# Multi-layer forward pass: attention, routed experts, latent attention, recurrent unit, gated feed-forward

A Trainium2 kernel in raw Bass, and a series of changes to it. Each change is traced through the code, then its result is given.

The sync engine streams every weight matrix as numbered units through six `raw` slots. The scalar engine rounds each unit into `whi`, the vector engine puts the remainder into `wlo`, each with three slots, and the tensor engine forms three products per pair in `triple`. The semaphores `raw_landed`, `hi_ready`, `lo_ready` and `unit_used` count units and order these four engines, while `ahead(u)` lets the splitting run up to unit `u + HL - 1`. Experts and feed-forward layers run as hardware loops of six units per trip, with `load_gated` forming the source addresses from the loop index. Activations are split the same way into `xh` and `xl`, and the recurrent layer passes `lr`, `li` and `lxc` between the scalar and vector engines under the `lru_` semaphores.

## The inputs

The reference program's inputs, by name, type and shape:

~~~text
x: float32 [1, 256, 1024]
g_mix: float32 [1, 1024]
w_in: float32 [1, 1024, 7936]
sinks: float32 [1, 16]
w_br_dil: float32 [1, 512, 1024]
w_br_swa: float32 [1, 1024, 1024]
w_out: float32 [1, 1024, 1024]
g_ffn: float32 [1, 1024]
w_group: float32 [1, 1024, 4]
b_group: float32 [1, 4]
w_router: float32 [1, 1024, 32]
b_router: float32 [1, 32]
w_e_gate: float32 [1, 32, 1024, 512]
w_e_up: float32 [1, 32, 1024, 512]
w_e_down: float32 [1, 32, 512, 1024]
g_final: float32 [1024]
mem_2: float32 [1, 256, 1024]
positions_2: int32 [1, 256]
ev_norm_2: float32 [1, 1024]
ev_w_in_2: float32 [1, 1024, 928]
ev_pool_w_2: float32 [1, 4, 128, 128]
ev_pool_scale_2: float32 [1, 512]
ev_q_norm_2: float32 [1, 256]
ev_w_q_up_2: float32 [1, 256, 768]
ev_kv_norm_2: float32 [1, 128]
ev_w_kv_up_2: float32 [1, 128, 1024]
ev_w_out_2: float32 [1, 1024, 1024]
od_norm_2: float32 [1, 1024]
od_w_in_2: float32 [1, 1024, 2048]
od_conv_w_2: float32 [1, 4, 1024]
od_conv_b_2: float32 [1, 1024]
od_w_rgate_2: float32 [1, 4, 256, 256]
od_b_rgate_2: float32 [1, 1024]
od_w_igate_2: float32 [1, 4, 256, 256]
od_b_igate_2: float32 [1, 1024]
od_lambda_2: float32 [1, 1024]
od_w_out_2: float32 [1, 1024, 1024]
xa_norm_x_2: float32 [2, 1024]
xa_norm_mem_2: float32 [2, 1024]
xa_w_q_2: float32 [2, 1024, 1024]
xa_w_kv_2: float32 [2, 1024, 2048]
xa_w_o_2: float32 [2, 1024, 1024]
ffn_norm_2: float32 [2, 1024]
ffn_w_gate_up_2: float32 [2, 1024, 5632]
ffn_w_down_2: float32 [2, 2816, 1024]
final_norm_2: float32 [1024]
~~~

## The kernel

This version passes the check below. Parts that the changes do not touch are left out, as marked.

~~~python
from contextlib import ExitStack
import numpy as np
import concourse.bass as bass
from concourse import mybir
F32 = mybir.dt.float32
F32R = mybir.dt.float32r
I32 = mybir.dt.int32
ALU = mybir.AluOpType
ACT = mybir.ActivationFunctionType
AX = mybir.AxisListType
P = 128
T = 256
D = 1024
DC = D // P
HD = 64
GROUPS = ((128, 1), (512, 4), (2048, 16))
DIL_HEADS = 8
SWA_HEADS = 16
SWA_WINDOW = 128
N_EXP, N_GRP, D_EXP = 32, 4, 512
D_FF = 2816
MLA_H, NOPE, ROPE, QK = 8, 64, 32, 96
XA_H, XA_HD = 4, 256
EPS = 1e-6
LRU_C = 8.0
FAR = -1e30
RAW = 6
HL = 3
UNIT = 2048
VECS = {}
# ... lines 31 to 36 left out
NV = _at
def shape_constants():
# ... lines 39 to 45 left out
    pats.append(np.where((back >= 0) & (back <= SWA_WINDOW - 1), back, 1e30))
    first = np.concatenate([*pats, np.eye(P),
                            np.broadcast_to(np.arange(N_GRP, 0, -1), (P, N_GRP)),
                            np.broadcast_to(np.arange(N_EXP, 0, -1), (P, N_EXP))], 1).astype(np.float32)
# ... lines 50 to 62 left out
    second = np.concatenate([causal, swap, put.reshape(P, -1), freq,
                             np.broadcast_to(cnt.reshape(1, -1), (P, 4 * T))], 1).astype(np.float32)
    return first, second
def slopes(n):
    return (2.0 ** (-8.0 * np.arange(1, n + 1) / n)).astype(np.float32)
def build(nc, t, out):
    with ExitStack() as ctx:
        def sb(name, shape, dt=F32):
            return ctx.enter_context(nc.sbuf_tensor(name, shape, dt))
        def sem(name):
            return ctx.enter_context(nc.semaphore(name))
# ... lines 74 to 89 left out
        ps = ctx.enter_context(nc.psum_tensor("ps", [P, 8, 512], F32))
# ... lines 91 to 96 left out
        def vcol(name, c):
            a = VECS[name][0] + c
            return vec[:, a:a + 1]
        def area(at, *shape):
            n = int(np.prod(shape))
            v = arena[:, at:at + n]
            if len(shape) == 2:
                v = v.rearrange("p (a b) -> p a b", a=shape[0])
            elif len(shape) == 3:
                v = v.rearrange("p (a b c) -> p a b c", a=shape[0], b=shape[1])
            return v
        def chunks(at, n):
            return area(at, n, T)
        qd, kd = chunks(0, 12), chunks(12 * T, 12)
        vd = area(24 * T, 2, 1536)
# ... lines 112 to 149 left out
        units = []
        def kview(w):
            return w.rearrange("(k p) n -> p k n", p=P)
        def cut(w, kc, step, n=None):
            v = kview(w)
            n = n or w.shape[-1]
            first = len(units)
            for a in range(0, n, step):
                b = min(a + step, n)
                units.append((v[:, :, a:b], kc, b - a))
            return range(first, len(units))
        u_in = cut(t["w_in"][0], DC, 256)
        u_br = []
        wd_, ws_ = kview(t["w_br_dil"][0]), kview(t["w_br_swa"][0])
        for a in range(0, D, 256):
            u_br.append(len(units))
# ... lines 166 to 173 left out
        def second_attention(l):
            um = cut(t["xa_w_kv_2"][l], DC, 256)
            uq = cut(t["xa_w_q_2"][l], DC, 256)
            uo = cut(t["xa_w_o_2"][l], DC, 256)
            return um, uq, uo
        def gated_ffn(l):
            at = (len(units), D_FF // 256)
            for j in range(3 * (D_FF // 256)):
                units.append(None)
            return at
        u_ev = cut(t["ev_w_in_2"][0], DC, 256)
        u_pool = len(units)
        units.append((t["ev_pool_w_2"][0].rearrange("g p n -> p g n"), 4, P))
        u_qup = len(units)
        units.append((kview(t["ev_w_q_up_2"][0]), 2, 768))
        u_kvup = len(units)
        units.append((kview(t["ev_w_kv_up_2"][0]), 1, 1024))
        u_evo = cut(t["ev_w_out_2"][0], DC, 256)
        u_xa = [second_attention(0)]
        ffn = [gated_ffn(0)]
        u_od = cut(t["od_w_in_2"][0], DC, 256)
        u_rg = len(units)
        for w in ("od_w_rgate_2", "od_w_igate_2"):
            units.append((t[w][0].rearrange("h (k p) n -> p (h k) n", p=P), DC, 256))
# ... lines 198 to 201 left out
        def wview(buf, u, kc, n):
            return buf[u % HL][:, 0:kc * n].rearrange("p (k n) -> p k n", k=kc)
        def usize(u):
            return units[u][1] * units[u][2] if units[u] else UNIT
        def score_bank(step, g):
            at = g * T if len(step["scores"]) == 3 else g * 512
            return ps[:, at // 512, at % 512:at % 512 + step["nk"]]
        def attention(kind, l=0):
            steps = []
# ... lines 211 to 249 left out
                            pv.append((HD * i, 0, [(mv[:, kt, h * HD:(h + 1) * HD], i, kt) for kt in range(qt + 1)]))
                        steps.append(dict(nk=nk, qt=qt, scores=sc, bias="causal", merged=False, sink=None,
                                          scale=float(QK) ** -0.5, pv=pv, last=qt == 1, y=[my[:, c, :]]))
            else:
                for h in range(XA_H):
                    for qt in range(2):
                        sc = [[(xq[:, 2 * h + k, qt * P:qt * P + P], xk[:, 2 * h + k, :]) for k in range(2)]]
                        pv = [(0, k, [(xv[:, kt, (2 * h + k) * P:(2 * h + k + 1) * P], 0, kt) for kt in range(2)])
                              for k in range(2)]
                        steps.append(dict(nk=T, qt=qt, scores=sc, bias=None, merged=False, sink=None,
                                          scale=float(XA_HD) ** -0.5, pv=pv, last=qt == 1,
                                          y=[xq[:, 2 * h, :], xq[:, 2 * h + 1, :]]))
            return steps
        lat = chunks(25 * T, 3)
        kr = area(28 * T, T)
        cosr, sinr = area(29 * T, T), area(30 * T, T)
        pooled = [area(8 * T + 1088 * b, 4, 16 + T) for b in range(3)]
        ypool = chunks(21 * T, 4)
        mk, mv = chunks(8 * T, 8), area(16 * T, 2, 512)
        mq, my = chunks(31 * T, 8), chunks(39 * T, 4)
        xq, xk, xv = chunks(8 * T, 8), chunks(16 * T, 8), area(24 * T, 2, 1024)
        lgate, lxb, lxc = chunks(8 * T, 8), area(16 * T, 8, T + 4), chunks(25 * T, 8)
        lr, li, lrc = chunks(33 * T, 8), chunks(41 * T, 8), chunks(54 * T, 8)
        reset, lsm = area(49 * T, T), area(50 * T, 10, 8)
        kswap = rstd[:, :].rearrange("p (a b) -> p a b", a=1)
        S = [scr[:, b * 768:(b + 1) * 768].rearrange("p (g k) -> p g k", g=3) for b in range(2)]
        PT = scr[:, 1536:2304].rearrange("p (b q) -> p b q", q=P)
        hbuf = scr[:, 0:2048].rearrange("p (c t) -> p c t", c=8)
        sil = [scr[:, 0:512], scr[:, 512:1024]]
        hid = [scr[:, 1024:1536], scr[:, 1536:2048]]
        ang = hbuf[:, 0:6, :]
        steps_a = attention("dil") + attention("swa")
        steps_m = attention("mla")
        steps_x = attention("xa")
        block = ctx.enter_context(nc.Block())
        @block.sync
        def _(sp):
            sp.dma_start(x[:], kview(t["xT"])).then_inc(x_landed, 16)
            sp.dma_start(vec[:], t["vecs"]).then_inc(consts_landed, 16)
            def load(u, src, base=None, i=None):
                if i is not None:
                    sp.wait_ge(lo_ready, i * 6 + (u - RAW + 1))
                elif u >= RAW:
                    sp.wait_ge(lo_ready, u - RAW + 1)
                kc, n = src.shape[1], src.shape[2]
                sp.dma_start(raw[u % RAW][:, 0:kc * n].rearrange("p (k n) -> p k n", k=kc),
                             src).then_inc(raw_landed[u % RAW], 16)
            def load_gated(p0, n, g, uu, d):
                load(p0, g(0, 0))
                load(p0 + 1, uu(0, 0))
                with sp.Fori(0, (n - 1) // 2) as i:
                    load(p0 + 2, g(i, 1), i=i)
                    load(p0 + 3, uu(i, 1), i=i)
                    load(p0 + 4, d(i, 0), i=i)
                    load(p0 + 5, g(i, 2), i=i)
                    load(p0 + 6, uu(i, 2), i=i)
                    load(p0 + 7, d(i, 1), i=i)
                if n % 2 == 0:
                    load(p0 + 3 * n - 4, g(n // 2 - 1, 1))
                    load(p0 + 3 * n - 3, uu(n // 2 - 1, 1))
                    load(p0 + 3 * n - 2, d(n // 2 - 1, 0))
                    load(p0 + 3 * n - 1, d(n // 2 - 1, 1))
                else:
                    load(p0 + 3 * n - 1, d(n // 2, 0))
            wg = t["w_e_gate"][0].rearrange("e (k p) n -> e p k n", p=P)
            wu = t["w_e_up"][0].rearrange("e (k p) n -> e p k n", p=P)
            wdn = t["w_e_down"][0].rearrange("e (h k p) n -> (e h) p k n", p=P, h=2)
            def expert_cols(w):
                return lambda i, c: w[i + c // 2][:, :, (c % 2) * 256:(c % 2) * 256 + 256]
            def expert_rows(i, c):
                return wdn[i * 2 + c]
            def ffn_cols(l, half):
                w = t["ffn_w_gate_up_2"][l][:, half * D_FF:(half + 1) * D_FF]
                first = kview(w[:, 0:256])
                rest = w[:, 256:].rearrange("(k p) (j b n) -> b j p k n", p=P, b=2, n=256)
                return lambda i, c: rest[c - 1][i] if c else first
            def ffn_rows(l):
                w = t["ffn_w_down_2"][l]
                pairs = w[0:D_FF - 256].rearrange("(j b k p) n -> b j p k n", p=P, k=2, b=2)
                last = kview(w[D_FF - 256:])
                return lambda i, c: last if isinstance(i, int) else pairs[c][i]
            u = 0
            while u < len(units):
                if u == moe[0]:
                    load_gated(u, moe[1], expert_cols(wg), expert_cols(wu), expert_rows)
                    u += 3 * moe[1]
                elif u in (ffn[0][0], ffn[1][0]):
                    l = 0 if u == ffn[0][0] else 1
                    load_gated(u, ffn[l][1], ffn_cols(l, 0), ffn_cols(l, 1), ffn_rows(l))
                    u += 3 * ffn[l][1]
                else:
                    load(u, units[u][0])
                    u += 1
                if u == RAW:
                    sp.dma_start(c1[:], t["const1"]).then_inc(consts_landed, 16)
                    sp.dma_start(rows[:, 0:16], t["sinks"].partition_broadcast(P)).then_inc(consts_landed, 16)
                    sp.dma_start(rows[:, 16:52], t["b_route"].partition_broadcast(P)).then_inc(consts_landed, 16)
            sp.wait_ge(result, 1)
            sp.dma_start(out.rearrange("(c p) t -> p c t", p=P), hbuf).then_inc(out_landed, 16)
            sp.wait_ge(out_landed, 16)
        @block.tensor
        def _(pe):
            st = dict(lin=0, norm=0, step=0, xl=0, y=0)
            def weights_in(u, i=None):
                add = 0 if i is None else i * 6
                pe.wait_ge(hi_ready, add + u + 1)
                pe.wait_ge(lo_ready, add + u + 1)
            def triple(o, parts, first=True, last=True, group=True):
                mm = None
                for a, (wh, wl, h, l) in enumerate(parts):
                    mm = nc.tensor.matmul(o, wh, h, start=first and a == 0, stop=False, skip_group_check=not group)
                    nc.tensor.matmul(o, wh, l, start=False, stop=False, skip_group_check=not group)
                    mm = nc.tensor.matmul(o, wl, h, start=False, stop=last and a == len(parts) - 1,
                                          skip_group_check=not group)
                return mm
            def lin_bank():
                m = st["lin"]
                st["lin"] += 1
                if m >= 2:
                    pe.wait_ge(lin_evac[m % 2], m // 2)
                return ps[:, 6 + m % 2, :].rearrange("p (c t) -> p c t", c=2)
            def feature_unit(u, hsrc=None, lsrc=None, k0=0):
                hsrc, lsrc = hsrc or xh, lsrc or xl
                _, kc, n = units[u]
                weights_in(u)
                o = lin_bank()
                wh, wl = wview(whi, u, kc, n), wview(wlo, u, kc, n)
                for b in range(-(-n // P)):
                    w = min(P, n - b * P)
                    mm = triple(o[0:w, b, :], [(wh[:, k, b * P:b * P + w], wl[:, k, b * P:b * P + w],
                                                hsrc[:, k0 + k, :], lsrc[:, k0 + k, :]) for k in range(kc)])
                mm.then_inc(unit_used, 1)
# ... lines 382 to 394 left out
            def norm(c, split=True):
                pe.wait_ge(sq_ready, st["norm"] + 1)
                for k in range(c):
                    mm = nc.tensor.matmul(ps[:, 5, 0:T], ones[:], hbuf[:, k, :], start=k == 0, stop=k == c - 1)
                mm.then_inc(ss_ready, 1)
                st["norm"] += 1
                if split:
                    split_in()
            def split_in():
                st["xl"] += 1
                pe.wait_ge(xl_ready, st["xl"])
            def all_out():
                for b in range(2):
                    pe.wait_ge(lin_evac[b], (st["lin"] + 1 - b) // 2)
            def score(s, step):
                if s >= 1:
                    pe.wait_ge(att_biased, s)
                for g, pairs in enumerate(step["scores"]):
                    o = score_bank(step, g)
                    for a, (q, k) in enumerate(pairs):
                        mm = nc.tensor.matmul(o, q, k, start=a == 0, stop=a == len(pairs) - 1)
                mm.then_inc(att_scored, 1)
            def turn(s, step):
                pe.wait_ge(att_probs, s + 1)
                if s >= 1:
                    pe.wait_ge(att_pt, s)
                b = 0
                for g in range(len(step["scores"])):
                    for kt in range(step["nk"] // P):
                        mm = nc.tensor.transpose(ps[:, 2 + b // 4, (b % 4) * P:(b % 4) * P + P],
                                                 S[s % 2][:, g, kt * P:kt * P + P], ident)
                        b += 1
                mm.then_inc(att_turned, 1)
            def mix(s, step, y):
                pe.wait_ge(att_pt, s + 1)
                if y >= 1 and step.get("opens"):
                    pe.wait_ge(att_out, y)
                per = step["nk"] // P
                for lo, k, pv in step["pv"]:
                    for a, (v, g, kt) in enumerate(pv):
                        w = v.shape[1]
                        mm = nc.tensor.matmul(ps[lo:lo + w, 4, k * T + step["qt"] * P:k * T + step["qt"] * P + P],
                                              v, PT[:, g * per + kt, :], start=a == 0, stop=a == len(pv) - 1)
                mm.then_inc(att_mixed, 1)
            def attend(steps, between=None):
                base = st["step"]
                score(base, steps[0])
                for a, step in enumerate(steps):
# ... lines 443 to 445 left out
                    if between:
                        between(a)
                    turn(s, step)
                    step["opens"] = a == 0 or steps[a - 1]["last"]
                    mix(s, step, st["y"])
# ... lines 451 to 453 left out
            def gated(p0, n, trio):
                def gu(u, j, jj, i=None):
                    for w, bank in ((u, 4 + (2 * j) % 4), (u + 1, 5 + (2 * j) % 4)):
                        weights_in(w, i)
                        if w == u and jj is not None:
                            pe.wait_ge(hid_ready, jj)
                        wh, wl = wview(whi, w, DC, T), wview(wlo, w, DC, T)
                        for b in range(2):
                            mm = triple(ps[:, bank, b * T:(b + 1) * T],
                                        [(wh[:, k, b * P:b * P + P], wl[:, k, b * P:b * P + P], xh[:, k, :],
                                          xl[:, k, :]) for k in range(DC)])
                        mm.then_inc(unit_used, 1)
                def down(u, j, jj, i=None, first=False, last=False):
                    weights_in(u, i)
                    pe.wait_ge(al_ready, jj)
                    wh, wl = wview(whi, u, 2, D), wview(wlo, u, 2, D)
                    for c in range(DC):
                        mm = triple(ps[:, c // 2, (c % 2) * T:(c % 2 + 1) * T],
                                    [(wh[:, k, c * P:c * P + P], wl[:, k, c * P:c * P + P],
                                      ah[:, 2 * (j % 2) + k, :], al[:, 2 * (j % 2) + k, :]) for k in range(2)],
                                    first=first and c % 2 == 0, last=last, group=False)
                    mm.then_inc(unit_used, 1)
                gu(p0, 0, None)
                gu(p0 + 2, 1, None)
                down(p0 + 4, 0, trio + 1, first=True)
                body = (n - 2) // 2
                with pe.Fori(0, body) as i:
                    gu(p0 + 5, 2, i * 2 + (trio + 1), i)
                    down(p0 + 7, 1, i * 2 + (trio + 2), i)
# ... lines 483 to 516 left out
            def gates_between(a):
                if a % 4 == 0:
                    feature_unit(u_in[23 + a // 4])
# ... lines 520 to 621 left out
            for a in range(2):
                u = u_rg + a
                weights_in(u)
                wh, wl = wview(whi, u, DC, 256), wview(wlo, u, DC, 256)
# ... lines 626 to 640 left out
        def _(act):
            st = dict(hi=0, lin=0, step=0, split=0, norm=0)
            def hi(u, i=None):
                act.wait_ge(raw_landed[u % RAW], (0 if i is None else i * 16) + 16 * (u // RAW + 1))
                if i is not None or u >= HL:
                    act.wait_ge(unit_used, (0 if i is None else i * 6) + (u - HL + 1))
                n = usize(u)
                nc.scalar.activation(whi[u % HL][:, 0:n], raw[u % RAW][:, 0:n], ACT.Copy).then_inc(hi_ready, 1)
            def ahead(u):
                while st["hi"] < min(u + HL, len(units)):
                    hi(st["hi"])
                    st["hi"] += 1
            def split_high(src, dst, used=None):
                st["split"] += 1
                act.wait_ge(h_ready, st["split"])
                if used is not None:
                    act.wait_ge(unit_used, used)
                nc.scalar.activation(dst, src, ACT.Copy).then_inc(xh_ready, 1)
            def norm(c, split=True):
                st["norm"] += 1
                act.wait_ge(ms_ready, st["norm"])
                nc.scalar.activation(rstd[:], rstd[:], ACT.Sqrt).then_inc(rstd_ready, 1)
                if split:
                    split_high(hbuf[:, 0:c, :], xh[:, 0:c, :])
            def evac(u, m, dst, func=ACT.Copy):
                act.wait_ge(unit_used, u + 1)
                nc.scalar.activation(dst, ps[:, 6 + m % 2, :].rearrange("p (c t) -> p c t", c=2),
                                     func).then_inc(lin_evac[m % 2], 1)
            def stage(us, dst=None):
                for a, u in enumerate(us):
                    ahead(u)
                    if dst and st["lin"] % 2 == 0:
                        evac(u, st["lin"], dst(a))
                    st["lin"] += 1
# ... lines 675 to 692 left out
            def copy_turned(s, step):
                act.wait_ge(att_turned, s + 1)
                if s >= 1:
                    act.wait_ge(att_mixed, s)
                n = len(step["scores"]) * step["nk"] // P
                last = nc.scalar.activation(PT[:, 0:min(n, 4), :],
                                            ps[:, 2, 0:min(n, 4) * P].rearrange("p (b q) -> p b q", q=P), ACT.Copy)
                if n > 4:
                    last = nc.scalar.activation(PT[:, 4:n, :],
                                                ps[:, 3, 0:(n - 4) * P].rearrange("p (b q) -> p b q", q=P), ACT.Copy)
                last.then_inc(att_pt, 1)
            def attend(steps, between=None):
                base = st["step"]
                exps(base, steps[0])
                for a, step in enumerate(steps):
                    if a + 1 < len(steps):
                        exps(base + a + 1, steps[a + 1])
                    copy_turned(base + a, step)
                    if between:
                        between(a)
                st["step"] += len(steps)
            def gated(p0, n, trio):
                def gate(u, j, free, i=None):
                    act.wait_ge(unit_used, (0 if i is None else i * 6) + (u + 2))
                    if free is not None:
                        act.wait_ge(hid_ready, free)
                    nc.scalar.activation(sil[j % 2], ps[:, 4 + (2 * j) % 4, :], ACT.Silu).then_inc(silu_done, 1)
                def high(j, ready, used=None, i=None):
                    act.wait_ge(hid_ready, ready)
                    if used is not None:
                        act.wait_ge(unit_used, (0 if i is None else i * 6) + used)
                    nc.scalar.activation(ah[:, 2 * (j % 2):2 * (j % 2) + 2, :],
                                         hid[j % 2].rearrange("p (c t) -> p c t", c=2), ACT.Copy).then_inc(ah_ready, 1)
                ahead(p0)
                gate(p0, 0, None)
                hi(p0 + 3)
# ... lines 729 to 734 left out
                body = (n - 2) // 2
                with act.Fori(0, body) as i:
                    for j in (2, 3):
                        u = p0 + 3 * j - 1
# ... lines 739 to 752 left out
            norm(8)
            stage(u_in[0:6], lambda a: qd[:, 2 * a:2 * a + 2, :])
            stage(u_in[6:12], lambda a: kd[:, 2 * a:2 * a + 2, :])
            stage(u_in[12:18], lambda a: vd[:, :, a * 256:(a + 1) * 256])
            stage(u_in[18:22], lambda a: qs[:, 2 * a:2 * a + 2, :])
            stage(u_in[22:23])
            def gates_out(a):
                k = a // 4
                if a % 4 == 3:
                    u = u_in[23 + k]
                    ahead(u)
                    evac(u, st["lin"], sg[:, 2 * k:2 * k + 2, :], ACT.Sigmoid)
                    st["lin"] += 1
# ... lines 766 to 785 left out
            split_high(ypool, ah[:])
            ahead(u_pool)
            norm(2)
            ahead(u_qup)
            act.wait_ge(angles, 1)
            nc.scalar.activation(sinr[0:QK, :], sinr[0:QK, :], ACT.Sin)
            nc.scalar.activation(cosr[0:QK, :], cosr[0:QK, :], ACT.Sin).then_inc(trig, 1)
            norm(1)
            ahead(u_kvup)
            attend(steps_m)
            split_high(ypool, xh[:, 0:4, :], u_kvup + 1)
            split_high(my, xh[:, 4:8, :])
            stage(u_evo)
            def cross(l):
                norm(8)
                stage(u_xa[l][0][0:4], lambda a: xk[:, 2 * a:2 * a + 2, :])
                stage(u_xa[l][0][4:8], lambda a: xv[:, :, a * 256:(a + 1) * 256])
                norm(8)
                stage(u_xa[l][1], lambda a: xq[:, 2 * a:2 * a + 2, :])
                attend(steps_x)
                split_high(xq, xh[:], u_xa[l][1][-1] + 1)
                stage(u_xa[l][2])
# ... lines 808 to 814 left out
            split_high(lxc, xh[:], u_od[-1] + 1)
            ahead(u_rg)
            act.wait_ge(unit_used, u_rg + 1)
            for c in range(DC):
                last = nc.scalar.activation(lr[:, c, :], ps[:, c // 2, (c % 2) * T:(c % 2 + 1) * T], ACT.Sigmoid,
                                            bias=vcol("b_r", c))
            last.then_inc(lru_r, 1)
            ahead(u_rg + 1)
            act.wait_ge(unit_used, u_rg + 2)
            for c in range(DC):
                last = nc.scalar.activation(li[:, c, :], ps[:, 4 + c // 2, (c % 2) * T:(c % 2 + 1) * T], ACT.Sigmoid,
# ... lines 826 to 834 left out
            nc.scalar.activation(lxc, lr, ACT.Sqrt).then_inc(lru_root, 1)
            split_high(lgate, xh[:], u_rg + 2)
            stage(u_odo)
            cross(1)
# ... lines 839 to 842 left out
        def _(dve):
            st = dict(lo=0, lin=0, step=0, split=0, norm=0, chain=0, y=0)
            v = nc.vector
            def link(ins):
                st["chain"] += 1
                ins.then_inc(dve_step, 1)
                dve.wait_ge(dve_step, st["chain"])
            def lo(u, i=None):
                dve.wait_ge(hi_ready, (0 if i is None else i * 6) + (u + 1))
                if i is not None or u >= HL:
                    dve.wait_ge(unit_used, (0 if i is None else i * 6) + (u - HL + 1))
                n = usize(u)
                v.tensor_tensor(wlo[u % HL][:, 0:n], raw[u % RAW][:, 0:n], whi[u % HL][:, 0:n].bitcast(F32),
                                ALU.subtract).then_inc(lo_ready, 1)
            def ahead(u):
                while st["lo"] < min(u + HL, len(units)):
                    lo(st["lo"])
                    st["lo"] += 1
            def split_low(src, high, low, used=None):
                st["split"] += 1
                dve.wait_ge(xh_ready, st["split"])
                if used is not None:
                    dve.wait_ge(unit_used, used)
                v.tensor_tensor(low, src, high.bitcast(F32), ALU.subtract).then_inc(xl_ready, 1)
            def norm(src, c, width, gain, dst=None):
# ... lines 868 to 878 left out
                if dst is None:
                    last.then_inc(h_ready, 1)
                    split_low(hbuf[:, 0:c, :], xh[:, 0:c, :], xl[:, 0:c, :])
                return last
            def bank(m):
                return ps[:, 6 + m % 2, :].rearrange("p (c t) -> p c t", c=2)
            def stage(us, dst=None):
                for a, u in enumerate(us):
                    ahead(u)
                    m = st["lin"]
                    if dst and m % 2 == 1:
                        dve.wait_ge(unit_used, u + 1)
                        v.tensor_copy(dst(a), bank(m)).then_inc(lin_evac[m % 2], 1)
                    st["lin"] += 1
            def all_out():
                for b in range(2):
                    dve.wait_ge(lin_evac[b], (st["lin"] + 1 - b) // 2)
            def residual(us):
                for a, u in enumerate(us):
                    ahead(u)
                    m = st["lin"]
                    dve.wait_ge(unit_used, u + 1)
                    v.tensor_tensor(x[:, 2 * a:2 * a + 2, :], bank(m), x[:, 2 * a:2 * a + 2, :],
                                    ALU.add).then_inc(lin_evac[m % 2], 1)
                    st["lin"] += 1
                all_out()
# ... lines 905 to 951 left out
                def out(a):
                    step = steps[a]
                    if step["last"]:
                        dve.wait_ge(att_mixed, base + a + 1)
                        w = len(step["y"])
                        v.tensor_copy(y_of(st["yk"], w), ps[:, 4, 0:w * T].rearrange("p (c t) -> p c t",
                                                                                    c=w)).then_inc(att_out, 1)
                        st["y"] += 1
                        st["yk"] += w
# ... lines 961 to 973 left out
            def gated(p0, n, trio, expert):
# ... lines 975 to 991 left out
                def low(j, g, used=None, i=None):
                    dve.wait_ge(ah_ready, g + 1)
                    if used is not None:
                        dve.wait_ge(unit_used, (0 if i is None else i * 6) + used)
                    v.tensor_tensor(al[:, 2 * (j % 2):2 * (j % 2) + 2, :],
                                    hid[j % 2].rearrange("p (c t) -> p c t", c=2),
                                    ah[:, 2 * (j % 2):2 * (j % 2) + 2, :].bitcast(F32),
                                    ALU.subtract).then_inc(al_ready, 1)
                ahead(p0)
                hidden(p0, 0, trio)
                lo(p0 + 3)
# ... lines 1003 to 1008 left out
                body = (n - 2) // 2
                with dve.Fori(0, body) as i:
                    for j in (2, 3):
                        u = p0 + 3 * j - 1
# ... lines 1013 to 1031 left out
            norm(x[:], 8, D, "g_mix")
            stage(u_in[0:6], lambda a: qd[:, 2 * a:2 * a + 2, :])
            stage(u_in[6:12], lambda a: kd[:, 2 * a:2 * a + 2, :])
            stage(u_in[12:18], lambda a: vd[:, :, a * 256:(a + 1) * 256])
            stage(u_in[18:22], lambda a: qs[:, 2 * a:2 * a + 2, :])
            ahead(u_in[22])
            dve.wait_ge(unit_used, u_in[22] + 1)
            v.tensor_copy(ks, bank(22)[:, 0:1, :])
# ... lines 1040 to 1043 left out
            def gates_ahead(a):
                if a % 4 == 3:
                    ahead(u_in[23 + a // 4])
                    st["lin"] += 1
            def y_a(k, w):
                return qd[:, k:k + w, :] if k < 4 else qs[:, k - 4:k - 4 + w, :]
            attend(steps_a, y_a, gates_ahead)
            all_out()
# ... lines 1052 to 1054 left out
            for k, u in enumerate(u_br):
                two = slice(2 * k, 2 * k + 2)
                sd, ss = sg[:, two, :], sg[:, 8 + 2 * k:10 + 2 * k, :]
                ahead(u)
                m = st["lin"]
                dve.wait_ge(unit_used, u + 1)
                v.tensor_tensor(hbuf[:, two, :], bank(m), sd, ALU.mult).then_inc(lin_evac[m % 2], 1)
                ahead(u + 1)
                dve.wait_ge(unit_used, u + 2)
                v.tensor_tensor(ss, bank(m + 1), ss, ALU.mult).then_inc(lin_evac[(m + 1) % 2], 1)
# ... lines 1065 to 1072 left out
            def col(a, n=1):
                return rt[:, :, a:a + n]
            def wide(a, n):
                return col(a).broadcast_to([P, 2, n])
            gkeys = gkey.unsqueeze(1).broadcast_to([P, 2, N_GRP])
            ekeys = ekey.unsqueeze(1).broadcast_to([P, 2, N_EXP])
            ahead(u_router)
            dve.wait_ge(unit_used, u_router + 1)
            m = st["lin"]
# ... lines 1082 to 1087 left out
            def first_max(dst, src, n, keys, top, key, kmax):
                link(v.tensor_reduce(col(top), src, AX.X, ALU.max))
                link(v.tensor_tensor(col(key, n), src, wide(top, n), ALU.is_equal))
                link(v.tensor_tensor(col(key, n), col(key, n), keys, ALU.mult))
                link(v.tensor_reduce(col(kmax), col(key, n), AX.X, ALU.max))
                link(v.tensor_tensor(dst, col(key, n), wide(kmax, n), ALU.is_equal))
# ... lines 1094 to 1130 left out
            for a, u in enumerate(u_ev):
                ahead(u)
                m = st["lin"]
                dve.wait_ge(unit_used, u + 1)
# ... lines 1135 to 1169 left out
            split_low(ypool, ah[:], al[:])
            ahead(u_pool)
            dve.wait_ge(unit_used, u_pool + 1)
            for g in range(4):
# ... lines 1174 to 1176 left out
            norm(lat[:, 0:2, :], 2, 256, "q_norm")
            ahead(u_qup)
            dve.wait_ge(unit_used, u_qup + 1)
            eight = lambda rows_, b: ps[0:rows_, b:b + 4, :].rearrange("p b (c t) -> p (b c) t", c=2)
            v.tensor_copy(mq[0:QK, :, :], eight(QK, 0)).then_inc(mq_there, 1)
            dve.wait_ge(trig, 1)
# ... lines 1183 to 1195 left out
            norm(lat[:, 2:3, :], 1, P, "kv_norm")
            ahead(u_kvup)
            dve.wait_ge(unit_used, u_kvup + 1)
            v.tensor_copy(mk[0:NOPE, :, :], eight(NOPE, 0))
            v.tensor_copy(mk[NOPE:QK, :, :], kr[NOPE:QK, :].unsqueeze(1).broadcast_to([ROPE, MLA_H, T]))
            v.tensor_copy(mv, ps[:, 6:8, :]).then_inc(kv_out, 1)
            attend(steps_m, lambda k, w: my[:, k:k + w, :])
            dve.sem_inc(h_ready, 2)
            split_low(ypool, xh[:, 0:4, :], xl[:, 0:4, :], u_kvup + 1)
            split_low(my, xh[:, 4:8, :], xl[:, 4:8, :])
            residual(u_evo)
            def cross(l):
                norm(mem, 8, D, f"xa_m{l}")
                stage(u_xa[l][0][0:4], lambda a: xk[:, 2 * a:2 * a + 2, :])
                stage(u_xa[l][0][4:8], lambda a: xv[:, :, a * 256:(a + 1) * 256])
                norm(x[:], 8, D, f"xa_x{l}")
                stage(u_xa[l][1], lambda a: xq[:, 2 * a:2 * a + 2, :])
                attend(steps_x, lambda k, w: xq[:, k:k + w, :])
                dve.sem_inc(h_ready, 1)
                split_low(xq, xh[:], xl[:], u_xa[l][1][-1] + 1)
                residual(u_xa[l][2])
            cross(0)
            norm(x[:], 8, D, "ffn0")
            gated(ffn[0][0], ffn[0][1], trio0[1], False)
            lam = vec[:, VECS["lam"][0]:VECS["lam"][0] + 8]
            row = lambda k: lsm[:, k, :]
            link(v.tensor_scalar(row(5), lam, -1.0, None, ALU.mult))
            v.tensor_tensor(row(0), row(5), lam, ALU.max).then_inc(lam_abs, 1)
            link(v.tensor_scalar(row(5), row(5), 0.0, None, ALU.max))
            dve.wait_ge(lam_exp, 1)
            link(v.tensor_scalar(row(2), row(1), 2.0, None, ALU.add))
            link(v.reciprocal(row(2), row(2)))
            link(v.tensor_tensor(row(2), row(2), row(1), ALU.mult))
            link(v.tensor_tensor(row(3), row(2), row(2), ALU.mult))
            link(v.tensor_scalar(row(4), row(3), 1.0 / 17, None, ALU.mult))
            for odd in range(15, 1, -2):
                link(v.scalar_tensor_tensor(out=row(4), in0=row(4), scalar=1.0 / odd, in1=row(3), op0=ALU.add,
                                            op1=ALU.mult))
            link(v.scalar_tensor_tensor(out=row(4), in0=row(4), scalar=1.0, in1=row(2), op0=ALU.add, op1=ALU.mult))
            link(v.scalar_tensor_tensor(out=row(4), in0=row(4), scalar=2.0, in1=row(5), op0=ALU.mult, op1=ALU.add))
            v.tensor_scalar(row(7), row(4), LRU_C / 2, None, ALU.mult).then_inc(lam_scale, 1)
            link(v.tensor_scalar(reset, posf, 0.0, None, ALU.is_equal))
            link(v.memset(lxb[:, :, 0:4], 0.0))
            norm(x[:], 8, D, "od_norm")
            for a, u in enumerate(u_od):
                ahead(u)
                m = st["lin"]
                dve.wait_ge(unit_used, u + 1)
                dst = lgate[:, 2 * a:2 * a + 2, :] if a < 4 else lxb[:, 2 * a - 8:2 * a - 6, 4:]
                v.tensor_copy(dst, bank(m)).then_inc(lin_evac[m % 2], 1)
                st["lin"] += 1
            all_out()
            for j in range(4):
                for c in range(DC):
                    src = lxb[:, c, 1 + j:1 + j + T]
                    w = vcol("conv_w", j * 8 + c)
                    if j == 0:
                        last = v.tensor_scalar(lxc[:, c, :], src, w, vcol("conv_b", c), ALU.mult, ALU.add)
                    else:
                        last = v.scalar_tensor_tensor(out=lxc[:, c, :], in0=src, scalar=w, in1=lxc[:, c, :],
                                                      op0=ALU.mult, op1=ALU.add)
                link(last)
            dve.sem_inc(h_ready, 1)
            split_low(lxc, xh[:], xl[:], u_od[-1] + 1)
            ahead(u_rg)
            ahead(u_rg + 1)
            dve.wait_ge(lru_i, 1)
            link(v.tensor_tensor(li, li, lxc, ALU.mult))
            dve.wait_ge(lru_t, 1)
            v.tensor_tensor(lr, lr, reset.unsqueeze(1).broadcast_to([P, DC, T]), ALU.max).then_inc(lru_t_max, 1)
            dve.wait_ge(lru_t_max, 1)
            link(v.tensor_scalar(lrc, lr, 1.0, None, ALU.add))
            link(v.reciprocal(lrc, lrc))
            dve.wait_ge(lru_root, 1)
            link(v.scalar_tensor_tensor(out=lxc, in0=lxc, scalar=2.0, in1=lrc, op0=ALU.mult, op1=ALU.mult))
            link(v.tensor_scalar(lr, lrc, 2.0, -1.0, ALU.mult, ALU.add))
            link(v.tensor_tensor(li, li, lxc, ALU.mult))
            for c in range(DC):
                last = v.tensor_tensor_scan(lrc[:, c, :], lr[:, c, :], li[:, c, :], 0.0, ALU.mult, ALU.add)
            link(last)
            dve.wait_ge(lru_gelu, 1)
            v.tensor_tensor(lgate, lgate, lrc, ALU.mult).then_inc(h_ready, 1)
            split_low(lgate, xh[:], xl[:], u_rg + 2)
            residual(u_odo)
            cross(1)
            norm(x[:], 8, D, "ffn1")
            gated(ffn[1][0], ffn[1][1], trio0[2], False)
            norm(x[:], 8, D, "final", dst=hbuf).then_inc(result, 1)
        @block.gpsimd
        def _(pool):
            pool.wait_ge(moe_starts, 1)
            pool.dma_start(mem, kview(t["memT"])).then_inc(second_landed, 16)
            pool.dma_start(c2, t["const2"]).then_inc(second_landed, 16)
            pool.dma_start(posi.bitcast(I32), t["positions_2"].partition_broadcast(P)).then_inc(second_landed, 16)
_BIG = ["w_in", "w_br_dil", "w_br_swa", "w_out", "w_e_gate", "w_e_up", "w_e_down", "ev_w_in_2", "ev_pool_w_2",
        "ev_w_q_up_2", "ev_w_kv_up_2", "ev_w_out_2", "od_w_in_2", "od_w_rgate_2", "od_w_igate_2", "od_w_out_2",
        "xa_w_q_2", "xa_w_kv_2", "xa_w_o_2", "ffn_w_gate_up_2", "ffn_w_down_2"]
def kernel(**inputs):
    import concourse.bacc as _bacc
    from concourse.bass_utils import run_bass_kernel_spmd as _run
    a = {k: np.asarray(v) for k, v in inputs.items()}
    arrays = {k: np.ascontiguousarray(a[k]) for k in _BIG}
    arrays["xT"] = np.ascontiguousarray(a["x"][0].T)
    arrays["memT"] = np.ascontiguousarray(a["mem_2"][0].T)
    arrays["positions_2"] = a["positions_2"].reshape(T)
    arrays["sinks"] = a["sinks"].reshape(SWA_HEADS)
    arrays["b_route"] = np.concatenate([a["b_group"][0], a["b_router"][0]])
    arrays["w_route"] = np.ascontiguousarray(
        np.concatenate([a["w_group"][0], a["w_router"][0]], 1).reshape(DC, P, 36).transpose(1, 0, 2).reshape(P, -1))
    cols = {"g_mix": a["g_mix"], "g_ffn": a["g_ffn"], "g_final": a["g_final"], "ev_norm": a["ev_norm_2"],
            "pool_scale": a["ev_pool_scale_2"], "q_norm": a["ev_q_norm_2"], "kv_norm": a["ev_kv_norm_2"],
            "od_norm": a["od_norm_2"], "conv_w": a["od_conv_w_2"], "conv_b": a["od_conv_b_2"],
            "b_r": a["od_b_rgate_2"], "b_i": a["od_b_igate_2"], "lam": a["od_lambda_2"],
            "xa_x0": a["xa_norm_x_2"][0], "xa_x1": a["xa_norm_x_2"][1], "xa_m0": a["xa_norm_mem_2"][0],
            "xa_m1": a["xa_norm_mem_2"][1], "ffn0": a["ffn_norm_2"][0], "ffn1": a["ffn_norm_2"][1],
            "final": a["final_norm_2"]}
    arrays["vecs"] = np.ascontiguousarray(np.concatenate([cols[n].reshape(-1, P).T for n in VECS], 1))
    arrays["const1"], arrays["const2"] = shape_constants()
    nc = _bacc.Bacc("TRN2", target_bir_lowering=False, num_devices=1)
    t = {k: nc.dram_tensor(f"{k}_dram", v.shape, mybir.dt.from_np(v.dtype), kind="ExternalInput").ap()
         for k, v in arrays.items()}
    out = nc.dram_tensor("out_dram", (D, T), F32, kind="ExternalOutput").ap()
    build(nc, t, out)
    r = _run(nc, [{f"{k}_dram": v for k, v in arrays.items()}], core_ids=[0])
    return np.ascontiguousarray(r.results[0]["out_dram"].T).reshape(1, T, D)
~~~

## The check

Each version is built for the chip and then run in the instruction-level simulator with its race detector on. The run must end, and the outputs must be finite and agree with the reference within bounds. A version can fail by a data race (a PSUM bank conflict among them), a semaphore race, a deadlock, NaN or inf, wrong values, a read of memory that it has not written, or a refusal by the build. The simulator fills memory that was never written with NaN and refuses most reads of bytes that still belong to an earlier tile.

## Change 1, to the kernel above

~~~diff
--- before.py
+++ after.py
@@ -297,7 +297,8 @@
             def load_gated(p0, n, g, uu, d):
                 load(p0, g(0, 0))
                 load(p0 + 1, uu(0, 0))
-                with sp.Fori(0, (n - 1) // 2) as i:
+                with sp.Fori(0, (n - 1) // 2) as count:
+                    i = sp.snap(count)
                     load(p0 + 2, g(i, 1), i=i)
                     load(p0 + 3, uu(i, 1), i=i)
                     load(p0 + 4, d(i, 0), i=i)
@@ -313,11 +314,11 @@
                     load(p0 + 3 * n - 1, d(n // 2, 0))
             wg = t["w_e_gate"][0].rearrange("e (k p) n -> e p k n", p=P)
             wu = t["w_e_up"][0].rearrange("e (k p) n -> e p k n", p=P)
-            wdn = t["w_e_down"][0].rearrange("e (h k p) n -> (e h) p k n", p=P, h=2)
+            wdn = t["w_e_down"][0].rearrange("e (k p) n -> e p k n", p=P)
             def expert_cols(w):
                 return lambda i, c: w[i + c // 2][:, :, (c % 2) * 256:(c % 2) * 256 + 256]
             def expert_rows(i, c):
-                return wdn[i * 2 + c]
+                return wdn[i + c // 2][:, (c % 2) * 2:(c % 2) * 2 + 2, :]
             def ffn_cols(l, half):
                 w = t["ffn_w_gate_up_2"][l][:, half * D_FF:(half + 1) * D_FF]
                 first = kview(w[:, 0:256])
@@ -1259,6 +1260,7 @@
             split_low(lxc, xh[:], xl[:], u_od[-1] + 1)
             ahead(u_rg)
             ahead(u_rg + 1)
+            ahead(u_rg + 2)
             dve.wait_ge(lru_i, 1)
             link(v.tensor_tensor(li, li, lxc, ALU.mult))
             dve.wait_ge(lru_t, 1)
~~~

The change snaps the `load_gated` counter, addresses `w_e_down` by expert and row slice, and adds `ahead(u_rg + 2)` on the vector engine before its `lru_i` wait. Two things are to be checked: whether `expert_rows` yields the same rows at each snapped `i`, and whether the `hi_ready` count that `lo(u_rg + 4)` awaits can be reached without later vector work.

An expert's `w_e_down` has 512 rows. In the view `(h k p)`, index `i * 2 + c` with `c` 0 or 1 is half `c` of expert `i`: rows `256c` to `256c + 255`, as two blocks of 128. In the new view the expert has four blocks, `i + c // 2` is `i`, and the slice takes blocks 0 and 1 or 2 and 3. The copy `i = sp.snap(count)` opens each trip, so rows and order agree at every `i`.

`lo(u_rg + 4)` waits for `hi_ready` at `u_rg + 5`. The scalar engine's `ahead(u_rg + 1)` leaves it at `u_rg + 4`, and the next `hi` belongs to `stage(u_odo)`, after the `ACT.Sqrt` on `lr`. That root needs the `lr` which the vector engine's maximum signals by `.then_inc(lru_t_max, 1)`, which stands below the new call.

So `lo` waits for `hi`, `hi` for the root, the root for the maximum, and the maximum for `lo`. Both queues are strict FIFO, as the Trainium skill, "PSUM — Partial Sum Buffer", states, and `lru_t_max` stays 0.

Verdict: it deadlocks.

Result: the version deadlocked.

~~~text
DeadlockException: Deadlock detected!
simulate(): machine quiescent with 6 timeline(s) still parked — deadlock:
  Core 0: DVE waits for ACT, ACT waits for DVE.
  The program has branches, so an instruction said to be still to come may never run.
  Core 0: DVE is stuck at I-11548 (EventSemaphore, just before kernel.py:856): hi_ready (Sem106) is 308 and must be >= 309. ACT I-9572 (Activation, kernel.py:649) would add 1, but comes 4 instructions after I-9566, where ACT is stuck; 32 more instructions would add to it.
  Core 0: ACT is stuck at I-9566 (Activation, kernel.py:836): lru_t_max (Sem168) is 0 and must be >= 1. DVE I-11554 (TensorTensor, kernel.py:1267) would add 1, but comes 4 instructions after I-11548, where DVE is stuck.
[cut]
~~~

## Change 2, to the kernel above

This one passes the check and is taken as given; a later change starts from it.

~~~diff
--- before.py
+++ after.py
@@ -297,7 +297,8 @@
             def load_gated(p0, n, g, uu, d):
                 load(p0, g(0, 0))
                 load(p0 + 1, uu(0, 0))
-                with sp.Fori(0, (n - 1) // 2) as i:
+                with sp.Fori(0, (n - 1) // 2) as count:
+                    i = sp.snap(count)
                     load(p0 + 2, g(i, 1), i=i)
                     load(p0 + 3, uu(i, 1), i=i)
                     load(p0 + 4, d(i, 0), i=i)
~~~

## Change 3, on top of change 2

~~~diff
--- before.py
+++ after.py
@@ -314,11 +314,11 @@
                     load(p0 + 3 * n - 1, d(n // 2, 0))
             wg = t["w_e_gate"][0].rearrange("e (k p) n -> e p k n", p=P)
             wu = t["w_e_up"][0].rearrange("e (k p) n -> e p k n", p=P)
-            wdn = t["w_e_down"][0].rearrange("e (h k p) n -> (e h) p k n", p=P, h=2)
+            wdn = t["w_e_down"][0].rearrange("e (k p) n -> e p k n", p=P)
             def expert_cols(w):
                 return lambda i, c: w[i + c // 2][:, :, (c % 2) * 256:(c % 2) * 256 + 256]
             def expert_rows(i, c):
-                return wdn[i * 2 + c]
+                return wdn[i + c // 2][:, (c % 2) * 2:(c % 2) * 2 + 2, :]
             def ffn_cols(l, half):
                 w = t["ffn_w_gate_up_2"][l][:, half * D_FF:(half + 1) * D_FF]
                 first = kview(w[:, 0:256])
~~~

The change views `w_e_down` by expert with four row blocks, and `expert_rows` picks an expert and slices two blocks in place of indexing half-experts. Two things are to be checked: whether `wdn[i + c // 2]` with its slice names the same rows in the same order as before, and whether the sync engine's registers suffice for the addresses formed from the snapped `i`.

Each expert has `D_EXP` = 512 rows of 1024 columns. The earlier view splits a row number as `256h + 128k + p` and indexes half-experts by `i * 2 + c`, so `c` of 0 or 1 gives rows `256c` to `256c + 255` of expert `i`. The new view splits it as `128k + p` with `k` from 0 to 3. `i + c // 2` is `i` for both values of `c`, and the slice takes `k` 0 and 1 or 2 and 3. Both forms yield a `[128, 2, 1024]` source with the same row under each `(p, k)`, so `load` still fills 2048 elements per partition in the same order.

The old offset was `(2i + c)` times 262144 elements, and the new one is `i` times 524288 plus the constant `262144c`. `expert_cols` steps by 1024 times 512, also 524288, per expert. Every address in that loop is thus one multiple of the snapped `i` plus a constant, and it is spent at its own `sp.dma_start`. The counter, the copy, one count and one address are live together, as in the version it starts from, which passes.

Verdict: it passes the check.

Result: the version passed the check.

## Change 4, on top of change 3

~~~diff
--- before.py
+++ after.py
@@ -320,15 +320,12 @@
             def expert_rows(i, c):
                 return wdn[i + c // 2][:, (c % 2) * 2:(c % 2) * 2 + 2, :]
             def ffn_cols(l, half):
-                w = t["ffn_w_gate_up_2"][l][:, half * D_FF:(half + 1) * D_FF]
-                first = kview(w[:, 0:256])
-                rest = w[:, 256:].rearrange("(k p) (j b n) -> b j p k n", p=P, b=2, n=256)
-                return lambda i, c: rest[c - 1][i] if c else first
+                w = t["ffn_w_gate_up_2"][l].rearrange("(k p) (h j n) -> h j p k n", p=P, h=2, n=256)
+                w0 = w[half]
+                return lambda i, c: w0[i * 2 + c]
             def ffn_rows(l):
-                w = t["ffn_w_down_2"][l]
-                pairs = w[0:D_FF - 256].rearrange("(j b k p) n -> b j p k n", p=P, k=2, b=2)
-                last = kview(w[D_FF - 256:])
-                return lambda i, c: last if isinstance(i, int) else pairs[c][i]
+                w = t["ffn_w_down_2"][l].rearrange("(j k p) n -> j p k n", p=P, k=2)
+                return lambda i, c: w[i * 2 + c]
             u = 0
             while u < len(units):
                 if u == moe[0]:
@@ -1260,6 +1257,7 @@
             split_low(lxc, xh[:], xl[:], u_od[-1] + 1)
             ahead(u_rg)
             ahead(u_rg + 1)
+            ahead(u_rg + 2)
             dve.wait_ge(lru_i, 1)
             link(v.tensor_tensor(li, li, lxc, ALU.mult))
             dve.wait_ge(lru_t, 1)
~~~

The change indexes the `ffn_cols` and `ffn_rows` blocks by `i * 2 + c` in a single view each, and adds `ahead(u_rg + 2)` before the vector engine's `lru_i` wait. Two things are to be checked: whether each `i * 2 + c` selects the block its unit needs, and whether `hi(u_rg + 4)` can be issued without vector work that follows the new call.

`D_FF` is 2816, or 11 pieces of 256. `w0[i * 2 + c]` starts at column `512i + 256c` of its half: `g(0, 0)` is piece 0, and the loop's `c` of 1 and 2 give pieces 1 to 10 over five trips. `w[i * 2 + c]` gives row pieces 0 to 9 in the loop, and `d(n // 2, 0)` gives piece 10. Every unit gets its block.

On the scalar engine `ahead(u_rg + 1)` ends with `hi(u_rg + 3)` and `hi_ready` at `u_rg + 4`. `hi(u_rg + 4)` comes in `stage(u_odo)`, behind the `ACT.Sqrt` that reads `lr`. The vector engine hands over that `lr` through its maximum with `.then_inc(lru_t_max, 1)`, below the new call.

Inside the call, `lo(u_rg + 4)` asks `hi_ready` for `u_rg + 5`. It waits for a `hi` behind the root, the root waits for `lru_t_max` at 1, and the maximum waits behind `lo`. The Trainium skill, "PSUM — Partial Sum Buffer", calls both queues strict FIFO, so the circle cannot open.

Verdict: it deadlocks.

Result: the version deadlocked.

~~~text
DeadlockException: Deadlock detected!
simulate(): machine quiescent with 6 timeline(s) still parked — deadlock:
  Core 0: DVE waits for ACT, ACT waits for DVE.
  The program has branches, so an instruction said to be still to come may never run.
  Core 0: DVE is stuck at I-11562 (EventSemaphore, just before kernel.py:853): hi_ready (Sem106) is 308 and must be >= 309. ACT I-9586 (Activation, kernel.py:646) would add 1, but comes 4 instructions after I-9580, where ACT is stuck; 32 more instructions would add to it.
  Core 0: ACT is stuck at I-9580 (Activation, kernel.py:833): lru_t_max (Sem168) is 0 and must be >= 1. DVE I-11568 (TensorTensor, kernel.py:1264) would add 1, but comes 4 instructions after I-11562, where DVE is stuck.
[cut]
~~~

## Change 5, on top of change 3

~~~diff
--- before.py
+++ after.py
@@ -320,15 +320,12 @@
             def expert_rows(i, c):
                 return wdn[i + c // 2][:, (c % 2) * 2:(c % 2) * 2 + 2, :]
             def ffn_cols(l, half):
-                w = t["ffn_w_gate_up_2"][l][:, half * D_FF:(half + 1) * D_FF]
-                first = kview(w[:, 0:256])
-                rest = w[:, 256:].rearrange("(k p) (j b n) -> b j p k n", p=P, b=2, n=256)
-                return lambda i, c: rest[c - 1][i] if c else first
+                w = t["ffn_w_gate_up_2"][l].rearrange("(k p) (h j n) -> h j p k n", p=P, h=2, n=256)
+                w0 = w[half]
+                return lambda i, c: w0[i * 2 + c]
             def ffn_rows(l):
-                w = t["ffn_w_down_2"][l]
-                pairs = w[0:D_FF - 256].rearrange("(j b k p) n -> b j p k n", p=P, k=2, b=2)
-                last = kview(w[D_FF - 256:])
-                return lambda i, c: last if isinstance(i, int) else pairs[c][i]
+                w = t["ffn_w_down_2"][l].rearrange("(j k p) n -> j p k n", p=P, k=2)
+                return lambda i, c: w[i * 2 + c]
             u = 0
             while u < len(units):
                 if u == moe[0]:
~~~

The change replaces the split views in `ffn_cols` and `ffn_rows` with a single view each, indexed by `i * 2 + c`. Two things are to be checked: whether that index selects the block each unit needs, both in the loop and in the loads outside it, and whether the sync engine's registers suffice for the addresses formed from the snapped `i`.

`D_FF` is 2816, so the 5632 columns of `ffn_w_gate_up_2` split into two halves of 11 pieces of 256. `w0[i * 2 + c]` begins at column `512i + 256c` of its half. The replaced `rest[c - 1][i]` began at `256 + 512i + 256(c - 1)`, which is the same column, and `first` is piece 0, selected by `g(0, 0)`. Over five trips `c` of 1 and 2 reach pieces 1 to 10. For rows, `w[i * 2 + c]` begins at row `512i + 256c`, exactly where `pairs[c][i]` began. The loop takes pieces 0 to 9, and `d(n // 2, 0)` is `w[10]`, rows 2560 to 2815, which `last` named. Block shapes stay `[128, 8, 256]` and `[128, 2, 1024]`.

As addresses, a column block adds 512 elements per `i` and a row block 524288, each plus a constant. One such address is formed for one `sp.dma_start` and is not read after it. The counter, its snapped copy, a wait count and that address are all that live together, as in the version it starts from, which passes, so the registers suffice.

Verdict: it passes the check.

Result: the version passed the check.

## Change 6, on top of change 3

~~~diff
--- before.py
+++ after.py
@@ -297,8 +297,8 @@
             def load_gated(p0, n, g, uu, d):
                 load(p0, g(0, 0))
                 load(p0 + 1, uu(0, 0))
-                with sp.Fori(0, (n - 1) // 2) as count:
-                    i = sp.snap(count)
+                with sp.Fori(1, (n - 1) // 2 + 1) as turn:
+                    i = turn - 1
                     load(p0 + 2, g(i, 1), i=i)
                     load(p0 + 3, uu(i, 1), i=i)
                     load(p0 + 4, d(i, 0), i=i)
~~~

The change drops `sp.snap(count)`, runs the `load_gated` loop from one, and forms `i` as `turn - 1`. Two things are to be checked: whether `i` covers the same values as before in the `lo_ready` waits and source indices, and whether the sync engine's registers suffice for every address and wait count formed from `turn - 1`.

The loop runs `turn` from 1 to `(n - 1) // 2`, and `i = turn - 1` therefore runs from 0 to `(n - 1) // 2 - 1`. With `n` = 11 these are five trips, `i` 0 to 4; the 64 expert halves make 31 trips, `i` 0 to 30. A wait `i * 6 + (u - RAW + 1)` starts at `u - 5` and rises by 6 per trip, one for each unit loaded. `wdn[i + c // 2]` is expert `turn - 1` for `c` 0 and 1, and `w[i + c // 2]` at `c` = 2 is expert `turn`, the next one. In the loop `i` is no Python integer, so `ffn_rows` takes `pairs[c][i]` and keeps `last` for the load after it.

The copy that the version it starts from kept through the body is gone, and the difference takes its place: one value for one value. Expert addresses are 524288 elements times `i` plus a constant for gate, up and down alike. Each ends at its `sp.dma_start`, each count at its `sp.wait_ge`, so the registers hold them.

Verdict: it passes the check.

Result: the version passed the check.

## Change 7, on top of change 3

~~~diff
--- before.py
+++ after.py
@@ -297,8 +297,7 @@
             def load_gated(p0, n, g, uu, d):
                 load(p0, g(0, 0))
                 load(p0 + 1, uu(0, 0))
-                with sp.Fori(0, (n - 1) // 2) as count:
-                    i = sp.snap(count)
+                with sp.Fori(0, (n - 1) // 2) as i:
                     load(p0 + 2, g(i, 1), i=i)
                     load(p0 + 3, uu(i, 1), i=i)
                     load(p0 + 4, d(i, 0), i=i)
@@ -320,15 +319,12 @@
             def expert_rows(i, c):
                 return wdn[i + c // 2][:, (c % 2) * 2:(c % 2) * 2 + 2, :]
             def ffn_cols(l, half):
-                w = t["ffn_w_gate_up_2"][l][:, half * D_FF:(half + 1) * D_FF]
-                first = kview(w[:, 0:256])
-                rest = w[:, 256:].rearrange("(k p) (j b n) -> b j p k n", p=P, b=2, n=256)
-                return lambda i, c: rest[c - 1][i] if c else first
+                w = t["ffn_w_gate_up_2"][l].rearrange("(k p) (h j n) -> h j p k n", p=P, h=2, n=256)
+                w0 = w[half]
+                return lambda i, c: w0[i * 2 + c]
             def ffn_rows(l):
-                w = t["ffn_w_down_2"][l]
-                pairs = w[0:D_FF - 256].rearrange("(j b k p) n -> b j p k n", p=P, k=2, b=2)
-                last = kview(w[D_FF - 256:])
-                return lambda i, c: last if isinstance(i, int) else pairs[c][i]
+                w = t["ffn_w_down_2"][l].rearrange("(j k p) n -> j p k n", p=P, k=2)
+                return lambda i, c: w[i * 2 + c]
             u = 0
             while u < len(units):
                 if u == moe[0]:
~~~

The change uses the `sp.Fori` counter directly in `load_gated` and indexes single views in `ffn_cols` and `ffn_rows` by `i * 2 + c`. Two things are to be checked: whether `i * 2 + c` selects the block each unit needs, both in the loop and outside it, and whether the sync engine's registers suffice for the addresses formed from the unsnapped `i`.

With `n` = 11, `load_gated` makes five trips, `i` from 0 to 4. `w0[i * 2 + c]` starts at column `512i + 256c` of the chosen half of 2816: `g(0, 0)` takes piece 0, and `c` of 1 and 2 take pieces 1 to 10. `w[i * 2 + c]` starts at row `512i + 256c`: the loop takes pieces 0 to 9, and `d(n // 2, 0)` with the integer 5 takes piece 10, rows 2560 to 2815. The loop's units end at `p0 + 31`, and this last load is unit `p0 + 32`. All eleven blocks arrive once, in `[128, 8, 256]` and `[128, 2, 1024]` form.

The loop value `i` is used inside the body only, where its expressions are evaluated anew each trip. A column address is 512 elements times `i` plus a constant, a row address 524288 times `i` plus a constant, as are the expert addresses. Each is spent at one `sp.dma_start`, and each wait count at one `sp.wait_ge`. Beside the counter only one count and one address are live, so the registers suffice.

Verdict: it passes the check.

Result: the version passed the check.
